# A change to a kernel

A Trainium2 kernel in Tile. Each change is traced through the code before it is run; then its result is given, and at the end why.

## The inputs

From the reference program:

~~~python
D_MODEL = 1024
BATCH = 1
SEQ = 4096
DEPTH = 2
N_HEADS = 16
N_KV_HEADS = 4
HEAD_DIM = 64
GROUP = N_HEADS // N_KV_HEADS
ATTN_WIDTH = N_HEADS * HEAD_DIM
KV_WIDTH = N_KV_HEADS * HEAD_DIM
WINDOW = 128
BLOCK = 128
ATTN_IN = 2 * ATTN_WIDTH + 2 * KV_WIDTH
POOL_WIDTH = D_MODEL
POOL_WINDOWS = (2, 4, 8, 16)
N_POOL_GROUPS = len(POOL_WINDOWS)
POOL_GC = POOL_WIDTH // N_POOL_GROUPS
POOL_IN = 2 * POOL_WIDTH
N_MIXERS = 2
N_A = (DEPTH + 1) // 2
N_B = DEPTH // 2
EPS = 1e-6
kernel_name = "hybrid_swa_sink_multiscale_pool"
_drawn_inputs = setup_inputs
def setup_inputs(seed: int = 0) -> dict:
    key = jax.random.key(seed)
    ks = jax.random.split(key, 12)
    out_scale = 1.0 / math.sqrt(2.0 * DEPTH)
    x = jax.random.normal(ks[0], (BATCH, SEQ, D_MODEL), jnp.float32)
    norm_g = 1.0 + 0.05 * jax.random.normal(ks[1], (DEPTH, D_MODEL), jnp.float32)
    attn_w_in = jax.random.normal(ks[2], (N_A, D_MODEL, ATTN_IN), jnp.float32) * D_MODEL ** -0.5
    attn_sinks = 0.5 * jax.random.normal(ks[3], (N_A, N_HEADS), jnp.float32)
    attn_w_out = jax.random.normal(ks[4], (N_A, ATTN_WIDTH, D_MODEL), jnp.float32) * ATTN_WIDTH ** -0.5 * out_scale
    pool_w_in = jax.random.normal(ks[5], (N_B, D_MODEL, POOL_IN), jnp.float32) * D_MODEL ** -0.5
    pool_w_mix = jax.random.normal(ks[6], (N_B, N_POOL_GROUPS, POOL_GC, POOL_GC), jnp.float32) * POOL_GC ** -0.5
    pool_scale = 1.0 + 0.1 * jax.random.normal(ks[7], (N_B, POOL_WIDTH), jnp.float32)
    pool_w_out = jax.random.normal(ks[8], (N_B, POOL_WIDTH, D_MODEL), jnp.float32) * POOL_WIDTH ** -0.5 * out_scale
    final_g = 1.0 + 0.05 * jax.random.normal(ks[9], (D_MODEL,), jnp.float32)
    return {"x": x, "norm_g": norm_g, "attn_w_in": attn_w_in, "attn_sinks": attn_sinks,
            "attn_w_out": attn_w_out, "pool_w_in": pool_w_in, "pool_w_mix": pool_w_mix,
            "pool_scale": pool_scale, "pool_w_out": pool_w_out, "final_g": final_g}
def setup_inputs(seed=0):
    import zlib
    import numpy as np
    out = dict(_drawn_inputs(seed))
    spreads = {}
    factors = {'norm_g': 2.839, 'attn_sinks': 31.392}
    for name, (base, spread) in spreads.items():
        noise = np.random.default_rng([zlib.crc32(name.encode()), seed]).standard_normal(out[name].shape)
        drawn = base * np.exp(spread * noise) if base else spread * noise
        out[name] = __import__('jax').numpy.asarray(drawn.astype(out[name].dtype))
    for name, factor in factors.items():
        out[name] = (out[name] * factor).astype(out[name].dtype)
    return out
~~~

## The kernel

This version passes the check below.

~~~python
from contextlib import ExitStack
import concourse.bass as bass
import concourse.tile as tile
from concourse import mybir
from concourse._compat import with_exitstack
from concourse.masks import make_identity
F32 = mybir.dt.float32
F32R = mybir.dt.float32r
I8 = mybir.dt.int8
AF = mybir.ActivationFunctionType
ALU = mybir.AluOpType
AX = mybir.AxisListType
PSUM = bass.MemoryType.PSUM
DRAM = bass.MemoryType.DRAM
S = 4096
D = 1024
NH = 16
G = 512
NG = S // G
NB = G // 128
NK = D // 128
UC = 256
NKV = 4
WINDOWS = (2, 4, 8, 16)
EPS = 1e-6
SCALE = 0.125
HUGE = -1.0e38
T = dict(sqA=2.5, sqAd=0.82, rsA=5.7, sqB=5.8, sqBd=0.5, rsB=7.95, tot=0.45, spr=0.3,
         xs=2.3, frs=5.3, fin=6.8, turn=0.9, pv=0.8, ws0=1.0, ws1=0.3, vt=0.65,
         vtd=0.2, k0=2.5, kd0=0.8, k1=6.8, kd1=0.7, k2=10.2, kd2=0.72, k3=13.2,
         kd3=0.57, wl0=2.0, wl1=1.2, res=1.55, xl=1.5, hc=0.01, a0=2.3, a1=4.6,
         a2=6.8, a3=9.3, ad=0.55, pl=1.3, pm=0.5, pmd=0.5, aturn=0.9, apv=0.8)
def f32(ap):
    return ap.bitcast(F32)
@with_exitstack
def trunk_kernel(ctx, tc, xt, ng, w_a_in, sinks, w_a_out, wu_t, wmix, pscale, w_b_z, w_b_out, fg, out):
    nc = tc.nc
    E = ctx.enter_context
    const = E(tc.tile_pool(name="const", bufs=1))
    dram = E(tc.tile_pool(name="dram", bufs=1, space=DRAM))
    hp = E(tc.tile_pool(name="hp", bufs=1))
    wp = E(tc.tile_pool(name="wp", bufs=1))
    sp = E(tc.tile_pool(name="sp", bufs=1))
    psum = E(tc.tile_pool(name="psum", bufs=1, space=PSUM))
    x1 = [dram.tile([4, 128, 2, G], F32, name=f"x1_{g}") for g in range(NG)]
    rsd = [dram.tile([1, G], F32, name=f"rsd_{g}") for g in range(3 * NG)]
    rsq = [dram.tile([1, G], F32, name=f"rsq_{g}") for g in range(3 * NG)]
    wum = [dram.tile([128, NK, UC], F32, name=f"wum_{j}") for j in range(4)]
    ident = const.tile([128, 128], F32, name="ident")
    make_identity(nc, ident)
    ng_sb = const.tile([128, 2, NK], F32, name="ng_sb")
    nsink = const.tile([128, NH], F32, name="nsink")
    sink = const.tile([128, NH], F32, name="sink")
    mhalf = const.tile([128, NB], F32, name="mhalf")
    nc.vector.memset(mhalf, -0.5)
    ones = const.tile([128, 1], F32, name="ones")
    nc.vector.memset(ones, 1.0)
    ones_r = const.tile([128, 128], F32R, name="ones_r")
    nc.scalar.copy(ones_r, ones.to_broadcast([128, 128]))
    fg_sb = const.tile([128, NK], F32, name="fg_sb")
    neg = const.tile([128, 1], F32, name="neg")
    nc.vector.memset(neg, HUGE)
    one8 = const.tile([128, 4, 128], I8, name="one8")
    nc.gpsimd.memset(one8, 1)
    mask = const.tile([128, 4, 128], I8, name="mask")
    nc.gpsimd.affine_select(out=mask, in_=one8, pattern=[[0, 4], [1, 128]], compare_op=ALU.is_ge,
                            fill=0.0, base=-1, channel_multiplier=-1)
    ucar = const.tile([128, 4, 2, 16], F32, name="ucar")
    nc.vector.memset(ucar, 0.0)
    cfix = const.tile([128, 4, 16], F32, name="cfix")
    nc.vector.memset(cfix, 1.0)
    for j, w in enumerate(WINDOWS):
        for t in range(w - 1):
            nc.gpsimd.memset(cfix[:, j, t:t + 1], float(w) / (t + 1))
    def const_loads():
        nc.sync.dma_start(ng_sb, ng)
        nc.sync.dma_start(sink, sinks.partition_broadcast(128))
        nc.vector.tensor_scalar(nsink, sink, -1.0, None, op0=ALU.mult)
        nc.sync.dma_start(fg_sb, fg)
    kt = sp.tile([128, NKV, 2, 128 + G], F32R, tag="kt", name="kt")
    vm = sp.tile([128, NB + 1, NKV, 128], F32R, tag="vm", name="vm")
    vp = sp.tile([128, NB + 1, NKV, 128], F32R, tag="vp", name="vp")
    vc = sp.tile([128, NB, NKV, 128], F32R, tag="vc", name="vc")
    pool_tiles = {}
    nc.vector.memset(kt[:, :, :, 0:128].bitcast(F32), 0.0)
    nc.vector.memset(vm[64:128, 0].bitcast(F32), 0.0)
    nc.vector.memset(vp[:, 0].bitcast(F32), 0.0)
    def mm_tile(name):
        return psum.tile([128, 2, 512], F32, tag="mm", bufs=2, name=name)
    def pt_tile(name):
        return psum.tile([128, 512], F32, tag="pt", bufs=2, name=name)
    a_t = {}
    def a_tile(j, s):
        a_t[j] = sp.tile([128, 2, 2 * G], F32R, tag=f"a{j}", name=f"a{j}_{s}")
        return a_t[j]
    def split_sb(dst_hi, dst_lo, src, lo_engine=None):
        nc.scalar.copy(dst_hi, src)
        (lo_engine or nc.vector).tensor_sub(dst_lo, src, f32(dst_hi))
    events = []
    def at(t, fn, *args):
        events.append((t, len(events), fn, args))
    wtiles = {}
    wraws = {}
    def w_load(U, src, hf):
        t = wp.tile([128, 4, UC], F32, tag="wraw", bufs=2, name=f"wraw{U}_{hf}")
        nc.sync.dma_start(t, src[:, 4 * hf:4 * hf + 4, :])
        wraws[U, hf] = t
    def w_split(U, hf, lo_engine=None):
        raw = wraws.pop((U, hf))
        t = wp.tile([128, 2, 4, UC], F32R, tag="w", bufs=3, name=f"w{U}_{hf}")
        split_sb(t[:, 0], t[:, 1], raw, lo_engine)
        wtiles[U, hf] = t
    xts = {}
    bcs = {}
    sums = {}
    hts = {}
    def xt_load(s):
        for n in range(4):
            t = sp.tile([128, 2, G], F32, tag="xt", bufs=4, name=f"xt{s}_{n}")
            nc.sync.dma_start(t, xt[s, n] if s < NG else x1[s - NG][n])
            xts[s, n] = t
    def square(key, n, t, engine):
        if n == 0:
            sums[key] = sp.tile([128, G], F32, tag="sq", bufs=1, name=f"sq{key}")
        for c in range(2):
            if n == c == 0:
                nc.scalar.activation(sums[key], t[:, c], AF.Square)
                continue
            q = sp.tile([128, G], F32, tag="th" if key == 0 and c else "sr", bufs=1, name=f"sr{key}_{n}_{c}")
            nc.scalar.activation(q, t[:, c], AF.Square)
            engine.tensor_add(sums[key], sums[key], q)
    rss = {}
    def rstd(key, near=False):
        sq = sums.pop(key)
        if near:
            p = pt_tile(f"ms{key}")
            for b in range(NB):
                nc.tensor.matmul(p[:, b:b + 1], sq[:, 128 * b:128 * b + 128], ones, start=True, stop=True)
            rss[key] = p[:, 0:NB]
            return
        parts = [sp.tile([128, G], F32R, tag=t, bufs=1, name=f"{t}{key}") for t in ("sr", "sl")]
        split_sb(*parts, sq)
        rss[key] = parts, sq
    def total(key):
        parts, sq = rss[key]
        p = pt_tile(f"ms{key}")
        for i, t in enumerate(parts):
            nc.tensor.matmul(p, ones_r, t, start=(i == 0), stop=(i == 1))
        nc.scalar.copy(sq[0:1], p[0:1])
        nc.sync.dma_start(rsd[key], sq[0:1])
        ms = const.tile([128, NB], F32, tag="mr", bufs=2, name=f"mr_{key}")
        nc.sync.dma_start(ms, rsd[key].rearrange("o (p c) -> (o p) c", c=NB))
        rss[key] = ms
    def spread(key, near=False):
        ms = const.tile([128, NB], F32, tag="ms", bufs=2, name=f"ms_{key}")
        rs = const.tile([128, NB], F32, tag="rs", bufs=2, name=f"rs_{key}")
        nc.vector.tensor_scalar(ms, rss.pop(key), 1.0 / D, EPS, op0=ALU.mult, op1=ALU.add)
        nc.gpsimd.tensor_tensor(rs, ms, mhalf, op=ALU.pow)
        if near:
            p = pt_tile(f"bc{key}")
            for b in range(NB):
                nc.tensor.matmul(p[:, 128 * b:128 * b + 128], rs[:, b:b + 1].to_broadcast([128, 128]), ident, start=True, stop=True)
            bcs[key] = p
            return
        nc.sync.dma_start(rsq[key].rearrange("o (p c) -> (o p) c", c=NB), rs)
        bc = sp.tile([128, G], F32, tag="bc", bufs=1, name=f"bc{key}")
        nc.sync.dma_start(bc, rsq[key][0].partition_broadcast(128))
        bcs[key] = bc
    def x_square(s, n):
        square(s, n, xts[s, n], nc.vector)
    def x_scale(s, k):
        t = xts[s, k // 2][:, k % 2]
        nc.vector.scalar_tensor_tensor(t, t, ng_sb[:, s // NG, k:k + 1], bcs[s], op0=ALU.mult, op1=ALU.mult)
    def h_chunk(s, k):
        h = hp.tile([128, 2, G], F32R, tag="h", bufs=NK, name=f"h{s}_{k}")
        split_sb(h[:, 0], h[:, 1], xts[s, k // 2][:, k % 2])
        hts[s, k] = h
    PASSES = ((0, 0), (0, 1), (1, 0))
    acc = {}
    def in_piece(U, k, rhs):
        if k == 0:
            acc[U] = mm_tile(f"mm{U}")
        ps, w = acc[U], wtiles[U, k // 4]
        for c in range(2):
            for i, (wl, hl) in enumerate(PASSES):
                nc.tensor.matmul(ps[:, c], w[:, wl, k % 4, 128 * c:128 * c + 128], rhs(k, hl),
                                 start=(k == 0 and i == 0), stop=(k == NK - 1 and i == 2))
    def v_piece(U, s, i8):
        if i8 == 0:
            acc[U] = mm_tile(f"mm{U}")
        ps = acc[U].rearrange("p a (b c) -> p (a b) c", b=2)
        b = i8 // 2
        for k in range(4 * (i8 % 2), 4 * (i8 % 2) + 4):
            for i, (wl, hl) in enumerate(PASSES):
                nc.tensor.matmul(ps[:, b], hts[s, k][:, hl, 128 * b:128 * b + 128], wtiles[U, k // 4][:, wl, k % 4],
                                 start=(k == 0 and i == 0), stop=(k == NK - 1 and i == 2))
    def h_rhs(s):
        return lambda k, hl: hts[s, k][:, hl]
    def a_rhs(k, hl):
        return a_t[k // 2][:, hl, (k % 2) * G:(k % 2) * G + G]
    qs = {}
    def ev_k(U, s):
        ps = acc.pop(U)
        if s > 0:
            for hl in range(2):
                nc.gpsimd.tensor_scalar(kt[:, :, hl, 0:128], f32(kt[:, :, hl, G:G + 128]), 1.0, 1.0, op0=ALU.mult, op1=ALU.mult)
        for j in range(NKV):
            r = 64 * (j % 2)
            src = ps[r:r + 64, j // 2]
            nc.scalar.copy(kt[r:r + 64, j, 0, 128:], src)
            nc.vector.tensor_sub(kt[r:r + 64, j, 1, 128:], src, f32(kt[r:r + 64, j, 0, 128:]))
        for j in range(NKV):
            r = 64 * (j % 2)
            d = 64 - r
            nc.scalar.copy(kt[d:d + 64, j, 0, 128:], f32(kt[r:r + 64, j, 0, 128:]))
            nc.vector.tensor_copy(kt[d:d + 64, j, 1, 128:], f32(kt[r:r + 64, j, 1, 128:]))
    def ev_q(U, s, j):
        ps = acc.pop(U)
        q = sp.tile([128, 4, G], F32R, tag="q", bufs=2, name=f"q{s}_{j}")
        for h in range(4):
            r = 64 * (h % 2)
            src = ps[r:r + 64, h // 2]
            nc.scalar.copy(q[r:r + 64, h], src)
            nc.vector.tensor_sub(q[64 - r:128 - r, h], src, f32(q[r:r + 64, h]))
        qs[s, j] = q
    def ev_v(U, s):
        ps = acc.pop(U)
        if s > 0:
            for t in (vm[64:128], vp):
                nc.gpsimd.tensor_scalar(t[:, 0], f32(t[:, NB]), 1.0, 1.0, op0=ALU.mult, op1=ALU.mult)
        ps = ps.rearrange("p a (b d) -> p (a b) d", d=64)
        for r in (0, 1):
            src = ps[64 * r:64 * r + 64]
            own = vm[64 * r:64 * r + 64, r:r + NB]
            v = own.rearrange("p b j d -> p (b j) d")
            nc.scalar.copy(v[:, :, 0:64], src)
            nc.vector.tensor_sub(v[:, :, 64:128], src, f32(v[:, :, 0:64]))
    def v_twice(b):
        for r in (0, 1):
            own = f32(vm[64 * r:64 * r + 64, b + r])
            twice = vc[:, b] if r else vp[:, b + 1]
            nc.scalar.copy(twice[64 * r:64 * r + 64], own)
            nc.vector.tensor_copy(twice[64 - 64 * r:128 - 64 * r], own)
    szs = {}
    def ev_z(U, s, j):
        ps = acc.pop(U)
        sz = sp.tile([128, 2, G], F32, tag="sz", bufs=1, name=f"sz{s}_{j}")
        for c in range(2):
            th = sp.tile([128, G], F32, tag="th", bufs=1, name=f"th{s}_{j}_{c}")
            nc.scalar.activation(th, ps[:, c], AF.Tanh, scale=0.5)
            nc.vector.scalar_tensor_tensor(sz[:, c], th, 1.0, ps[:, c], op0=ALU.add, op1=ALU.mult)
        szs[s, j] = sz
    def gate(s, j, o):
        sz = szs.pop((s, j)).rearrange("p c t -> p (c t)")
        nc.vector.scalar_tensor_tensor(sz, o.rearrange("p c t -> p (c t)"), 0.5, sz, op0=ALU.mult, op1=ALU.mult)
        a = a_tile(j, s)
        split_sb(a[:, 0], a[:, 1], sz)
    its = {}
    obufs = {}
    def it_scores(s, j, b):
        ps = psum.tile([128, 4, 256], F32, tag="s", bufs=1, name=f"s{s}_{j}_{b}")
        for h in range(4):
            for hl in range(2):
                nc.tensor.matmul(ps[:, h], qs[s, j][:, h, 128 * b:128 * b + 128], kt[:, j, hl, 128 * b:128 * b + 256],
                                 start=(hl == 0), stop=(hl == 1))
        sc = ps[:, :, 128:256]
        if s == 0 and b == 0:
            nc.vector.copy_predicated(sc, mask, neg.unsqueeze(2).to_broadcast([128, 4, 128]))
        else:
            nc.vector.copy_predicated(sc, mask, ps[:, :, 0:128])
        mx = const.tile([128, 4], F32, tag="mx", bufs=2, name=f"mx{s}_{j}_{b}")
        nm = const.tile([128, 4], F32, tag="nm", bufs=2, name=f"nm{s}_{j}_{b}")
        es = const.tile([128, 4], F32, tag="es", bufs=2, name=f"es{s}_{j}_{b}")
        sm = const.tile([128, 4], F32, tag="sm", bufs=2, name=f"sm{s}_{j}_{b}")
        nc.vector.tensor_reduce(mx, sc, axis=AX.X, op=ALU.max)
        nc.vector.scalar_tensor_tensor(nm, mx, -SCALE, nsink[:, 4 * j:4 * j + 4], op0=ALU.mult, op1=ALU.min)
        P = sp.tile([128, 4, 128], F32, tag="P", bufs=2, name=f"P{s}_{j}_{b}")
        for h in range(4):
            nc.scalar.activation(P[:, h], sc[:, h], AF.Exp, bias=nm[:, h:h + 1], scale=SCALE, accum_out=sm[:, h:h + 1])
        nc.vector.tensor_add(es, nm, sink[:, 4 * j:4 * j + 4])
        nc.scalar.activation(es, es, AF.Exp)
        nc.vector.tensor_add(sm, sm, es)
        nc.vector.reciprocal(sm, sm)
        nc.gpsimd.tensor_mul(P, P, sm.unsqueeze(2).to_broadcast([128, 4, 128]))
        its[s, j, b] = P
    def it_turn(s, j, b):
        P = its.pop((s, j, b))
        p = pt_tile(f"pT{s}_{j}_{b}")
        for h in range(4):
            nc.tensor.transpose(p[:, 128 * h:128 * h + 128], P[:, h], ident)
        m1 = sp.tile([128, 2, 4, 128], F32R, tag="m1", bufs=1, name=f"m1_{s}_{j}_{b}")
        m2 = sp.tile([128, 4, 128], F32R, tag="m2", bufs=1, name=f"m2_{s}_{j}_{b}")
        pv = p.rearrange("p (h q) -> p h q", h=4)
        nc.scalar.copy(m1[:, 0], pv)
        nc.vector.tensor_sub(m1[:, 1], pv, f32(m1[:, 0]))
        for r in range(2):
            own, other = slice(64 * r, 64 * r + 64), slice(64 - 64 * r, 128 - 64 * r)
            cols = own
            nc.vector.tensor_sub(m2[other, :, cols], pv[own, :, cols], f32(m1[own, 0, :, cols]))
            after = dict(pattern=[[0, 4], [-1, 64]], base=-1, channel_multiplier=1)
            upto = dict(pattern=[[0, 4], [1, 64]], base=0, channel_multiplier=-1)
            keep = after if r == 0 else upto
            drop = dict(upto if r == 0 else after)
            drop["pattern"] = [[0, 8], drop["pattern"][1]]
            nc.gpsimd.affine_select(out=m2[own, :, cols], in_=f32(m1[own, 0, :, cols]), compare_op=ALU.is_ge, fill=0.0, **keep)
            mv = m1.rearrange("p l h q -> p (l h) q")[own, :, cols]
            nc.gpsimd.affine_select(out=mv, in_=f32(mv), compare_op=ALU.is_ge, fill=0.0, **drop)
            mv = m2[other, :, cols]
            nc.gpsimd.affine_select(out=mv, in_=f32(mv), compare_op=ALU.is_ge, fill=0.0, **keep)
        its[s, j, b] = (m1, m2)
    def it_pv(s, j, b):
        m1, m2 = its.pop((s, j, b))
        if b == 0:
            obufs[s, j] = sp.tile([128, 2, G], F32, tag="o", bufs=2, name=f"o{s}_{j}")
        o = obufs[s, j]
        po = pt_tile(f"po{s}_{j}_{b}")
        for hl in range(2):
            nc.tensor.matmul(po, vm[:, b, j], m1[:, hl].rearrange("p h q -> p (h q)"), start=(hl == 0), stop=False)
        ph = po.rearrange("p (h q) -> p h q", h=4)
        nc.tensor.matmul(ph[:, :, 0:64], vp[:, b, j], m2[:, :, 0:64], start=False, stop=False)
        nc.tensor.matmul(ph[:, :, 64:128], vc[:, b, j], m2[:, :, 64:128], start=False, stop=True)
        pv = po.rearrange("p (c r q) -> p c r q", c=2, r=2)
        tmp = sp.tile([128, 2, 128], F32, tag="tmp", bufs=2, name=f"tmp{s}_{j}_{b}")
        for r in range(2):
            d, e = 64 * r, 64 - 64 * r
            nc.scalar.copy(tmp[d:d + 64], pv[e:e + 64, :, r])
            nc.vector.tensor_add(o[d:d + 64, :, 128 * b:128 * b + 128], pv[d:d + 64, :, r], tmp[d:d + 64])
    def gate_a(s, j):
        gate(s, j, obufs.pop((s, j)))
    us = {}
    def ev_u(U, s, j):
        ps = acc.pop(U)
        first = s == NG
        u = sp.tile([128, 2, G + 16], F32, tag="q", bufs=2, name=f"u{s}_{j}")
        nc.scalar.copy(u[:, :, 0:16], ucar[:, j])
        nc.scalar.copy(u[:, :, 16:], ps)
        nc.scalar.copy(ucar[:, j], u[:, :, G:G + 16])
        if "sums" not in pool_tiles:
            pool_tiles["sums"] = sp.tile([128, 2, 2, G + 16], F32, tag="vm", name="sums")
        tmps = [pool_tiles["sums"][:, i] for i in range(2)]
        w = WINDOWS[j]
        src, step, lo, i = u, 1, 0, 0
        while step < w:
            dst = tmps[i]
            lo += step
            nc.vector.tensor_add(dst[:, :, lo:], src[:, :, lo:], src[:, :, lo - step:G + 16 - step])
            src, step, i = dst, 2 * step, 1 - i
        if first:
            nc.vector.tensor_mul(src[:, :, 16:32], src[:, :, 16:32], cfix[:, j].unsqueeze(1).to_broadcast([128, 2, 16]))
        p = sp.tile([128, 2, G], F32, tag="o", bufs=2, name=f"p{s}_{j}")
        nc.vector.scalar_tensor_tensor(p, src[:, :, 16:], 1.0 / w, u[:, :, 16:], op0=ALU.mult, op1=ALU.subtract)
        us[s, j] = p
    def gate_b(s, j):
        gate(s, j, us.pop((s, j)))
    ress = {}
    rslot = [0]
    def res_load(s, n):
        if s < NG:
            t = sp.tile([128, 2, G], F32, tag="res", bufs=2, name=f"res{s}_{n}")
            nc.sync.dma_start(t, xt[s, n])
        else:
            i = rslot[0] % 5
            rslot[0] += 1
            if "res" not in pool_tiles:
                pool_tiles["res"] = sp.tile([128, 5, 2, G], F32, tag="kt", name="resb")
            t = pool_tiles["res"][:, i]
            nc.sync.dma_start(t, x1[s - NG][n])
        ress[s, n] = t
    def ev_o(U, s, n):
        ps = acc.pop(U)
        t = ress[s, n]
        if s == 2 * NG - 1 and n == 3:
            return
        nc.vector.tensor_add(t, t, ps)
        if s < NG:
            nc.sync.dma_start(x1[s][n], t)
            del ress[s, n]
            return
        square(NG + s, n, t, nc.vector)
    HT = G // 2
    def last_piece(U, i8):
        s, half = 2 * NG - 1, i8 // 4
        cols = slice(HT * half, HT * half + HT)
        if i8 % 4 == 0:
            acc[U] = mm_tile(f"mm{U}_{half}")
        ps = acc[U]
        for k in range(2 * (i8 % 4), 2 * (i8 % 4) + 2):
            for c in range(2):
                for i, (wl, hl) in enumerate(PASSES):
                    nc.tensor.matmul(ps[:, c, 0:HT], wtiles[U, k // 4][:, wl, k % 4, 128 * c:128 * c + 128], a_rhs(k, hl)[:, cols],
                                     start=(k == 0 and i == 0), stop=(k == NK - 1 and i == 2))
        if i8 % 4 == 3:
            t, sm = ress[s, 3], sums[NG + s]
            for c in range(2):
                nc.vector.tensor_add(t[:, c, cols], t[:, c, cols], ps[:, c, 0:HT])
                q = sp.tile([128, HT], F32, tag="th" if c else "sr", bufs=1, name=f"sr_last{half}_{c}")
                nc.scalar.activation(q, t[:, c, cols], AF.Square)
                nc.vector.tensor_add(sm[:, cols], sm[:, cols], q)
    def last_rstd(half):
        key = 3 * NG - 1
        sq = sums[key]
        p = pt_tile(f"ms{key}_{half}")
        for b in range(2):
            nc.tensor.matmul(p[:, b:b + 1], sq[:, HT * half + 128 * b:HT * half + 128 * b + 128], ones, start=True, stop=True)
        rss[key] = p[:, 0:2]
    def last_final(half):
        s, key = 2 * NG - 1, 3 * NG - 1
        cols = slice(HT * half, HT * half + HT)
        ms = const.tile([128, 2], F32, tag="ms", bufs=2, name=f"ms_{key}_{half}")
        rs = const.tile([128, 2], F32, tag="rs", bufs=2, name=f"rs_{key}_{half}")
        nc.vector.tensor_scalar(ms, rss.pop(key), 1.0 / D, EPS, op0=ALU.mult, op1=ALU.add)
        nc.gpsimd.tensor_tensor(rs, ms, mhalf[:, 0:2], op=ALU.pow)
        p = pt_tile(f"bc{key}_{half}")
        for b in range(2):
            nc.tensor.matmul(p[:, 128 * b:128 * b + 128], rs[:, b:b + 1].to_broadcast([128, 128]), ident, start=True, stop=True)
        for k in range(NK):
            t = ress[s, k // 2][:, k % 2, cols]
            nc.vector.scalar_tensor_tensor(t, t, fg_sb[:, k:k + 1], p[:, 0:HT], op0=ALU.mult, op1=ALU.mult)
            if k % 2:
                nc.sync.dma_start(out[s - NG, k // 2][:, :, cols], ress[s, k // 2][:, :, cols])
    def final(s):
        bc = bcs.pop(NG + s)
        for k in range(NK):
            t = ress[s, k // 2][:, k % 2]
            nc.vector.scalar_tensor_tensor(t, t, fg_sb[:, k:k + 1], bc, op0=ALU.mult, op1=ALU.mult)
            if k % 2:
                nc.sync.dma_start(out[s - NG, k // 2], ress.pop((s, k // 2)))
    pw = {}
    def prep_load(g):
        if g == 0:
            pw["scale"] = sp.tile([128, D], F32, tag="o", bufs=2, name="pscale")
        raw = sp.tile([128, 2, UC], F32, tag="P", bufs=2, name=f"mixraw{g}")
        nc.sync.dma_start(raw, wmix[:, 2 * g:2 * g + 2])
        pw[g] = sp.tile([128, 2, 2, UC], F32R, tag="sz", bufs=1, name=f"mix{g}")
        split_sb(pw[g][:, 0], pw[g][:, 1], raw)
        for c in range(2):
            raw = wp.tile([128, D], F32, tag="wraw", bufs=2, name=f"uraw{g}_{c}")
            nc.sync.dma_start(raw, wu_t[g, c])
            t = a_tile(2 * (g % 2) + c, f"prep{g}")
            split_sb(t[:, 0], t[:, 1], raw)
            pw[g, c] = t
        if g == 0:
            nc.sync.dma_start(pw["scale"], pscale.partition_broadcast(128))
    def prep_mm(g, hf):
        ps = psum.tile([128, 4, UC], F32, tag="s", bufs=1, name=f"prep{g}_{hf}")
        for kk in range(4):
            k = 4 * hf + kk
            i = 0
            for c in range(2):
                for ul, ml in PASSES:
                    nc.tensor.matmul(ps[:, kk], pw[g, c][:, ul, 128 * k:128 * k + 128], pw[g][:, ml, c],
                                     start=(i == 0), stop=(i == 5))
                    i += 1
        st = sp.tile([128, 4, UC], F32, tag="res", bufs=2, name=f"wst{g}_{hf}")
        nc.vector.tensor_mul(st, ps, pw["scale"][:, UC * g:UC * g + UC].unsqueeze(1).to_broadcast([128, 4, UC]))
        nc.sync.dma_start(wum[g][:, 4 * hf:4 * hf + 4, :], st)
    U = 0
    def unit(kind, s, j, t):
        nonlocal U
        u = U
        U += 1
        if kind == "out":
            src = (w_a_out if s < NG else w_b_out)[j]
        elif s < NG:
            src = w_a_in[{"q": j, "k": 4, "v": 5, "z": 6 + j}[kind]]
        else:
            src = wum[j] if kind == "u" else w_b_z[j]
        if u == 0:
            for hf in range(2):
                at(-8.85, w_load, u, src, hf)
                at(-8.05, w_split, u, hf, nc.gpsimd if hf else nc.vector)
        else:
            at(t - T["wl0"], w_load, u, src, 0)
            at(t - T["wl1"], w_load, u, src, 1)
            at(t - T["ws0"], w_split, u, 0)
            at(t - T["ws1"], w_split, u, 1)
        if kind == "out":
            at(t - T["res"], res_load, s, j)
        for i in range(8):
            if kind == "out" and s == 2 * NG - 1 and j == 3:
                at(t + i / 8, last_piece, u, i)
            elif kind == "out":
                at(t + i / 8, in_piece, u, i, a_rhs)
            elif kind == "v":
                at(t + i / 8, v_piece, u, s, i)
            else:
                at(t + i / 8, in_piece, u, i, h_rhs(s))
        end = t + 0.999
        if kind == "k":
            at(end, ev_k, u, s)
        elif kind == "v":
            at(end, ev_v, u, s)
            for b in range(NB):
                at(end + T["vt"] + T["vtd"] * b, v_twice, b)
        elif kind == "out":
            at(end, ev_o, u, s, j)
        else:
            at(end, {"q": ev_q, "z": ev_z, "u": ev_u}[kind], u, s, j)
    base = 0.0
    at(-9, xt_load, 0)
    at(-8.9, prep_load, 0)
    at(-8.8, const_loads)
    for n in range(4):
        at(-8.5, x_square, 0, n)
    at(-8.1, rstd, 0, True)
    at(-8.0, spread, 0, True)
    for k in range(NK):
        at(-7.9, x_scale, 0, k)
        at(-7.9, h_chunk, 0, k)
    for hf in range(2):
        at(-7.8, prep_mm, 0, hf)
    for g in range(1, 4):
        at(g - T["pl"], prep_load, g)
        for hf in range(2):
            at(g - T["pm"] + T["pmd"] * hf - 0.0005, prep_mm, g, hf)
    for s in range(2 * NG + 1):
        outs = [("out", n) for n in range(4)] if s > 0 else [None] * 4
        if s < NG:
            order = [("k", 0), ("q", 0), ("v", 0), outs[0], outs[1], ("q", 1), outs[2], outs[3], ("z", 0), ("q", 2),
                     ("z", 1), ("q", 3), ("z", 2), ("z", 3)]
        elif s == NG:
            order = [("u", 0), ("z", 0), ("u", 1)] + outs + [("z", 1), ("u", 2), ("z", 2), ("u", 3), ("z", 3)]
        elif s < 2 * NG:
            order = [("u", 0)] + outs + [("z", 0), ("u", 1), ("z", 1), ("u", 2), ("z", 2), ("u", 3), ("z", 3)]
        else:
            order = outs
        order = [o for o in order if o]
        for i, (kind, j) in enumerate(order):
            unit(kind, s - 1 if kind == "out" else s, j, base + i)
        L = len(order)
        if s < NG:
            sc = ([T["k%d" % (i // 4)] + T["kd%d" % (i // 4)] * (i % 4) for i in range(16)] if s else
                  [T["a%d" % (i // 4)] + T["ad"] * (i % 4) for i in range(16)])
            turn, pv = (T["turn"], T["pv"]) if s else (T["aturn"], T["apv"])
            for i in range(16):
                j, b, t = i // 4, i % 4, base + sc[i]
                at(t, it_scores, s, j, b)
                at(t + turn, it_turn, s, j, b)
                at(t + turn + pv, it_pv, s, j, b)
            for j in range(4):
                t = max(base + order.index(("z", j)) + 1.0, base + sc[4 * j + 3] + turn + pv)
                at(t, gate_a, s, j)
        elif s < 2 * NG:
            for j in range(4):
                at(base + max(order.index(("z", j)), order.index(("out", 3))) + 1.0, gate_b, s, j)
        if s > NG:
            if s == 2 * NG:
                for half, t in ((0, 3.85), (1, 4.0)):
                    at(base + t, last_rstd, half)
                    at(base + t + 0.1, last_final, half)
            else:
                at(base + T["frs"], rstd, NG + s - 1)
                at(base + T["frs"] + T["tot"], total, NG + s - 1)
                at(base + T["frs"] + T["tot"] + T["spr"], spread, NG + s - 1)
                at(base + T["fin"], final, s - 1)
        if s + 1 < 2 * NG:
            at(base + T["xl"], xt_load, s + 1)
            for n in range(4):
                at(base + (T["sqA"] + T["sqAd"] * n if s < NG else T["sqB"] + T["sqBd"] * n), x_square, s + 1, n)
            r = T["rsA"] if s < NG else T["rsB"]
            at(base + r, rstd, s + 1)
            at(base + r + T["tot"], total, s + 1)
            at(base + r + T["tot"] + T["spr"], spread, s + 1)
            for k in range(NK):
                at(base + L - T["xs"] + k / 8, x_scale, s + 1, k)
                at(base + L - 1 + (k + 1) / 8 + T["hc"], h_chunk, s + 1, k)
        base += L
    for t, _, fn, args in sorted(events, key=lambda e: e[:2]):
        fn(*args)
_INS = ["xt", "ng", "w_a_in", "sinks", "w_a_out", "wu_t", "wmix", "pscale", "w_b_z", "w_b_out", "fg"]
def _layout(np, i):
    def units(w):
        return w.reshape(NK, 128, -1, UC).transpose(2, 1, 0, 3)
    x = i["x"][0]
    w_b = i["pool_w_in"][0]
    return {
        "xt": x.T.reshape(4, 2, 128, NG, G).transpose(3, 0, 2, 1, 4),
        "ng": i["norm_g"].reshape(2, NK, 128).transpose(2, 0, 1),
        "w_a_in": units(i["attn_w_in"][0]),
        "sinks": i["attn_sinks"][0],
        "w_a_out": units(i["attn_w_out"][0]),
        "wu_t": w_b[:, :D].T.reshape(4, 2, 128, D),
        "wmix": i["pool_w_mix"][0].reshape(8, 128, UC).transpose(1, 0, 2),
        "pscale": i["pool_scale"][0],
        "w_b_z": units(w_b[:, D:]),
        "w_b_out": units(i["pool_w_out"][0]),
        "fg": i["final_g"].reshape(NK, 128).T,
    }
def kernel(**inputs):
    import numpy as np
    import concourse.bacc as bacc
    from concourse.bass_utils import run_bass_kernel_spmd
    laid = _layout(np, {k: np.asarray(v) for k, v in inputs.items()})
    nc = bacc.Bacc("TRN2", target_bir_lowering=False, num_devices=1, dynamic_dma_scratch_size=1024)
    arrays, args = {}, []
    for name in _INS:
        a = np.ascontiguousarray(laid[name])
        arrays[f"in_{name}"] = a
        args.append(nc.dram_tensor(f"in_{name}", a.shape, mybir.dt.from_np(a.dtype), kind="ExternalInput").ap())
    shape = (NG, 4, 128, 2, G)
    args.append(nc.dram_tensor("out_0", shape, F32, kind="ExternalOutput").ap())
    with tile.TileContext(nc) as tc:
        trunk_kernel(tc, *args)
    r = run_bass_kernel_spmd(nc, [arrays], core_ids=[0])
    y = r.results[0]["out_0"].reshape(shape)
    return np.ascontiguousarray(y.transpose(0, 4, 1, 3, 2).reshape(1, S, D))
~~~

## The check

Each version is built for the chip and then run in the instruction-level simulator with its race detector on. The run must end, and the outputs must be finite and agree with the reference within bounds. A version can fail by a data race, a semaphore race, a deadlock, NaN or inf, wrong values, a read of memory that it has not written, or a refusal by the build. The simulator fills memory that was never written with NaN and refuses most reads of bytes that still belong to an earlier tile. Tile gives a tile its slot at its first write; tiles of one tag take their slots in the order in which the code first writes them, while other ready work may be reordered; a deadlock over slots is found when the kernel is built.

## Change 1, to the kernel above

~~~diff
--- before.py
+++ after.py
@@ -26,7 +26,7 @@
 SCALE = 0.125
 HUGE = -1.0e38
 T = dict(sqA=2.5, sqAd=0.82, rsA=5.7, sqB=5.8, sqBd=0.5, rsB=7.95, tot=0.45, spr=0.3,
-         xs=2.3, frs=5.3, fin=6.8, turn=0.9, pv=0.8, ws0=1.0, ws1=0.3, vt=0.65,
+         xs=2.3, frs=5.3, fin=6.8, turn=0.9, pv=0.8, ws0=1.0, ws1=0.3, wr0=1.0, wr1=0.5, vt=0.65,
          vtd=0.2, k0=2.5, kd0=0.8, k1=6.8, kd1=0.7, k2=10.2, kd2=0.72, k3=13.2,
          kd3=0.57, wl0=2.0, wl1=1.2, res=1.55, xl=1.5, hc=0.01, a0=2.3, a1=4.6,
          a2=6.8, a3=9.3, ad=0.55, pl=1.3, pm=0.5, pmd=0.5, aturn=0.9, apv=0.8)
@@ -46,6 +46,7 @@
     rsd = [dram.tile([1, G], F32, name=f"rsd_{g}") for g in range(3 * NG)]
     rsq = [dram.tile([1, G], F32, name=f"rsq_{g}") for g in range(3 * NG)]
     wum = [dram.tile([128, NK, UC], F32, name=f"wum_{j}") for j in range(4)]
+    wparts = {}
     ident = const.tile([128, 128], F32, name="ident")
     make_identity(nc, ident)
     ng_sb = const.tile([128, 2, NK], F32, name="ng_sb")
@@ -105,10 +106,16 @@
         t = wp.tile([128, 4, UC], F32, tag="wraw", bufs=2, name=f"wraw{U}_{hf}")
         nc.sync.dma_start(t, src[:, 4 * hf:4 * hf + 4, :])
         wraws[U, hf] = t
-    def w_split(U, hf, lo_engine=None):
+    def w_split(U, hf, key, lo_engine=None):
         raw = wraws.pop((U, hf))
         t = wp.tile([128, 2, 4, UC], F32R, tag="w", bufs=3, name=f"w{U}_{hf}")
         split_sb(t[:, 0], t[:, 1], raw, lo_engine)
+        wtiles[U, hf] = t
+        wparts[key, hf] = dram.tile([128, 2, 4, UC], F32, name=f"wparts_{U}_{hf}")
+        nc.sync.dma_start(wparts[key, hf], f32(t))
+    def w_again(U, hf, key):
+        t = wp.tile([128, 2, 4, UC], F32R, tag="w", bufs=3, name=f"w{U}_{hf}")
+        nc.sync.dma_start(f32(t), wparts[key, hf])
         wtiles[U, hf] = t
     xts = {}
     bcs = {}
@@ -465,15 +472,19 @@
             src = w_a_in[{"q": j, "k": 4, "v": 5, "z": 6 + j}[kind]]
         else:
             src = wum[j] if kind == "u" else w_b_z[j]
+        key = (s // NG, kind, j)
         if u == 0:
             for hf in range(2):
                 at(-8.85, w_load, u, src, hf)
-                at(-8.05, w_split, u, hf, nc.gpsimd if hf else nc.vector)
-        else:
+                at(-8.05, w_split, u, hf, key, nc.gpsimd if hf else nc.vector)
+        elif s % NG == 0:
             at(t - T["wl0"], w_load, u, src, 0)
             at(t - T["wl1"], w_load, u, src, 1)
-            at(t - T["ws0"], w_split, u, 0)
-            at(t - T["ws1"], w_split, u, 1)
+            at(t - T["ws0"], w_split, u, 0, key)
+            at(t - T["ws1"], w_split, u, 1, key)
+        else:
+            at(t - T["wr0"], w_again, u, 0, key)
+            at(t - T["wr1"], w_again, u, 1, key)
         if kind == "out":
             at(t - T["res"], res_load, s, j)
         for i in range(8):
~~~

### Trace

1. The diff, hunk by hunk.
   - `T` gains `wr0=1.0` and `wr1=0.5`.
   - `wparts = {}` is a Python dictionary for DRAM tiles.
   - `w_split` gains `key`. After the split it creates a DRAM tile `[128, 2, 4, UC]` F32 named `wparts_{U}_{hf}` and stores `f32(t)` to it on the sync queue.
   - `w_again` is new. It takes a tile of tag `w` (bufs 3) and fills it with one sync DMA from `wparts[key, hf]`.
   - `unit` forms `key = (s // NG, kind, j)`. Units with `s % NG == 0` load and split as before; the rest call `w_again` at t-1.0 and t-0.5.

2. Does every `w_again` find its key, with the right weights? `unit` receives `s - 1 if kind == "out" else s`.
   - Loop s=0 makes keys (0,k,0), (0,v,0), (0,q,0..3), (0,z,0..3). Loop s=1 passes s=0 for its out units and makes (0,out,0..3). That is 14 keys.
   - Loop s=8 makes (1,u,j) and (1,z,j), while its outs carry s=7, so 7//8=0 and (0,out,n) is read. Loop s=9 passes s=8 for its outs and makes (1,out,n). That is 12 more keys.
   - Middle trip, loop s=5: q,j reads (0,q,j), out n carries s=4 and reads (0,out,n). Last trip, loop s=16: the outs carry s=15, 15//8=1, and read (1,out,n).
   - `src` depends on layer, kind and j only, which is exactly the key. `wum[j]` is complete before its first load in the last attention loop, so the cached u parts are final.

3. Is each dictionary entry set before its use when events run? Events are sorted by time. (0,k,0) is set at -8.05 and first read at 14-1.0 = 13. (0,out,0) is a unit of loop s=1 at base 14, position 3, so it is split at 16 and 16.7. Its next use is loop s=2, base 14+14... loop 1 has 14+4-4=14 entries only if outs count; the list holds k, q0, v, four outs, q1, z0, q2, z1, q3, z2, z3, which is 14, while loop 0 without outs has 10.

4. Correction to step 3: loop 0 has length 10, so base for s=1 is 10, and (0,k,0) is first read again at 9.0. (0,out,0) is split at 12.0 and 12.7, and the next use is in loop 2, base 24, at 26.0. Every key is made one whole loop before its re-read, so nothing is missing.

5. Do the 52 DRAM tiles share one slot, since the pool has `bufs=1`? Each has its own name, `wparts_{U}_{hf}`, with U unique. The lists `x1`, `rsd`, `rsq` and `wum` take their many live tiles from this same pool with no tag but distinct names, and all eight `x1` tiles are live together. The 52 tiles are therefore distinct here too. The total is 52 x 1 MiB of HBM, small beside 24 GiB.

6. Are the DMA operands legal? `f32(t)` is called on a whole tile; `rstd` already passes whole F32R tiles through `split_sb`, whose `f32(dst_hi)` does the same bitcast. Both sides of both DMAs are then F32 with shape [128,2,4,256]. The Trainium skill's DMA page says a cast needs the GpSimd queue and that a float32r destination always casts; the bitcast on `w_again`'s destination avoids that cast. Per partition 8 KiB is contiguous, far from the descriptor limit.

7. May a matmul read as F32R bytes that a plain F32 access wrote? The bytes in DRAM are a bit copy of values already written through F32R outputs by `nc.scalar.copy` and `tensor_sub`, so the matmul sees the same bits as at s=0. On the form, `kt[:, :, :, 0:128].bitcast(F32)` is memset and then read as F32R by `it_scores` at s=0, b=0, so a memset of such an operand through an F32 view is not refused. Whether a DMA writer is treated differently is not shown.

8. Is the DRAM read ordered after the store? Both go through tile accesses that Tile tracks, as with `rsd[key]`, which is written and read back by DMA in `total`. The DMA page says two DMAs are ordered only by the completion semaphore, and Tile issues that wait for the dependence on the DRAM tile. The store also reads `t`, so the `w` slot is not released until the store has finished.

9. Can three `w` slots deadlock with the earlier time 0.5? Take a regular unit at t: hf0 is read at t..t+0.375, hf1 at t+0.5..t+0.875. The next unit's hf0 is taken at t (three live), its hf1 at t+0.5, when the last read of hf0 already stands in the code. That closes.
   For `v`, `i8` alternates halves: hf0 is read last at i8=6, t+0.75, after the next hf1's DMA at t+0.5. The DMA then waits on the sync queue for matmuls issued later in code. Do those matmuls need anything behind that DMA? They need `hts` (made by `h_chunk` before the loop), their own weights, and `acc` taken at i8=0.

10. Other PE work in that gap: `it_scores` for b=0 at base+2.5 uses `qs`, `kt`, `sink`, and the `s` banks, all produced earlier. `x_square` uses `xts` loaded at base+1.5, ahead in the queue. Nothing between needs a later sync DMA, so PE reaches i8=6, the slot frees and the DMA goes on. The old time t+0.7 also lay before t+0.75, with ACT and VectorE as the waiting engines.

11. Can the mix of the two paths upset `wraw` or the stores? In loop 1 out units load at t-2.0 and t-1.2 and split at t-1.0 and t-0.3; each raw tile has its split, and units that reload take no `wraw`. The store at a split waits for ACT and the lo engine, which wait for a load ahead in the queue and for slots whose stores are also ahead. In the last unit, `last_piece` reads hf0 again at i8=4,5, but no later unit asks for a slot. No cycle appears.

12. Weighing: SBUF and PSUM do not grow, keys and contents match, and DRAM reuse is tracked. The riskiest new access is the `w_again` DMA into a slot that `v`'s late matmuls still read; it is closed by the slot release on those matmuls, which depend on nothing behind the DMA. A small doubt stays on step 7's form. The forecast is a pass.

Verdict before the run: it passes the check (chance of passing: 85 in 100).

### Result

The version passed the check. It also gave the right result on a Trainium2 chip.

## Why change 1 passed

A near version was refused by the build:

~~~text
ValueError: only gpsimd can initiate dmas that cast (dtypes that differ, or float32r to float32r), but attempted to cast in_=AP(tensor=Tile(name='w0_0_251', shape=VecI64([128, 2, 4, 256]), dtype=dt.float32r, base_partition=0, manual_sbuf_range=None, manual_base_name=None, donated_from=None), offset=0, ap=[[2048, 128], [1024, 2], [256, 4], [1, 256]], const_val=None, runtime_checks=(), dep_tracking_offset=None) to out=AP(tensor=Tile(name='wparts_0_0_254', shape=VecI64([128, 2, 4, 256]), dtype=dt.float32r, base_partition=0, manual_sbuf_range=None, manual_base_name=None, donated_from=None), offset=0, ap=[[2048, 128], [1024, 2], [256, 4], [1, 256]], const_val=None, runtime_checks=(), dep_tracking [cut]
~~~

From that version to this one:

~~~diff
--- before.py
+++ after.py
@@ -112,9 +112,9 @@
         split_sb(t[:, 0], t[:, 1], raw, lo_engine)
         wtiles[U, hf] = t
-        wparts[key, hf] = dram.tile([128, 2, 4, UC], F32R, name=f"wparts_{U}_{hf}")
-        nc.sync.dma_start(wparts[key, hf], t)
+        wparts[key, hf] = dram.tile([128, 2, 4, UC], F32, name=f"wparts_{U}_{hf}")
+        nc.sync.dma_start(wparts[key, hf], f32(t))
     def w_again(U, hf, key):
         t = wp.tile([128, 2, 4, UC], F32R, tag="w", bufs=3, name=f"w{U}_{hf}")
-        nc.sync.dma_start(t, wparts[key, hf])
+        nc.sync.dma_start(f32(t), wparts[key, hf])
         wtiles[U, hf] = t
     xts = {}
~~~

The change could most easily have broken in the type of the new DMAs. `w_split` and `w_again` move a float32r tile, tag `w`, on the sync queue. The near version declared `wparts` as `F32R` and passed `t` bare on both sides. The build refused its store, from `w0_0_251` to `wparts_0_0_254`, both float32r: "only gpsimd can initiate dmas that cast (dtypes that differ, or float32r to float32r)". The rule comes from that message. The Trainium skill's DMA page agrees: a float32r source is read as float32, so a float32r destination always casts.

This version declares the DRAM tile `F32` and uses `f32(t)` at both ends, so both DMAs are plain float32 copies and the split bits return unchanged. The near version's `dma_start(t, wparts[key, hf])` also had a float32r destination, but the message names only the store.

The rest holds because `key = (s // NG, kind, j)` fixes `src`. Each of the 26 keys is split at its first unit, well before any `w_again`. The earlier slot request also closes: `v`'s last read of half 0, at t+0.75, needs nothing behind the DMA issued at t+0.5.

The trace in hindsight. Step 6 decided it: it found both sides of both DMAs to be F32, so that neither casts. The bitcast it names is the one on `w_again`'s destination, while the near version was refused at the store in `w_split`. Step 3 is false: "first read at 14-1.0 = 13" should be 9.0, because loop 0 has 10 units. Its "split at 16 and 16.7" should be 12.0 and 12.7, with the re-read at 26.0. Step 4 put both right. Three details were missed, and none changes a conclusion. In step 2 only `wum[0]` is first loaded in the last attention loop; the others are loaded in loop 8, and `wum[0]` is written at -7.8, before loop 0, the other three in loop 0. In step 9 the last `h_chunk` of a loop stands at base+0.01, not before the loop, though still before `v`. Step 10's list of PE work omits `it_pv(s-1, 3, 3)` at base+2.61, which reads only on-chip tiles made earlier. The other counts stand on recount: 14 + 12 keys, 52 tiles of 1 MiB, 8 KiB per partition.

The result settles the doubt left in step 7 for this case: here a float32 DMA from the DRAM tile in `wparts` may fill a tile that matmuls read as float32r. It also settles that the 52 DRAM tiles of step 5 are distinct, and the slot order in steps 9 and 10 for the build.

To carry over. When a change stores or reloads a float32r tile by a DMA on the sync queue, check the dtype of both operands: a float32r destination counts as a cast, which only GpSimd may issue, unless both sides are viewed as float32.
